# Moving the sparse-attention key transpose from TensorE to VectorE squares and a DRAM round trip, with renumbered transpose-bank uses and reordered PE, ACT and DVE work

A Trainium2 kernel in raw Bass, reviewed for correctness before it was run.

## The reference

~~~python
import math
import jax, jax.numpy as jnp
from jax import lax
import numpy as np
D_MODEL = 1024
BATCH = 1
SEQ = 256
DEPTH = 2
D_MIX = D_MODEL
DIFF_WIDTH = D_MIX // 2
DSA_WIDTH = D_MIX - DIFF_WIDTH
DIFF_HEADS = 4
DIFF_V_DIM = DIFF_WIDTH // DIFF_HEADS
DIFF_QK_DIM = DIFF_V_DIM // 2
DSA_HEADS = 4
DSA_HEAD_DIM = DSA_WIDTH // DSA_HEADS
IDX_HEADS = 8
IDX_DIM = 64
INDEX_TOPK = 256
ROPE_THETA = 500000.0
ROPE_FRACTION = 4
Q_BLOCK = 128
NORM_EPS = 1e-6
SUBLN_EPS = 1e-5
LN_EPS = 1e-6
SPLIT_SIZES = (
    DIFF_WIDTH, DIFF_WIDTH, DIFF_WIDTH, DIFF_WIDTH,
    DSA_WIDTH, DSA_WIDTH, DSA_WIDTH, DSA_WIDTH,
    IDX_HEADS * IDX_DIM, IDX_DIM, IDX_HEADS,
)
N_IN = sum(SPLIT_SIZES)
SPLIT_OFFSETS = [int(o) for o in np.cumsum(SPLIT_SIZES)[:-1]]
kernel_name = 'hybrid_diffattn_dsa_parallel_heads'
def rms_norm(x, w, eps):
    xf = x.astype(jnp.float32)
    y = xf * lax.rsqrt(jnp.mean(xf * xf, axis=-1, keepdims=True) + eps)
    return (y * w.astype(jnp.float32)).astype(x.dtype)
def layer_norm(x, w, b, eps):
    xf = x.astype(jnp.float32)
    mu = jnp.mean(xf, axis=-1, keepdims=True)
    xc = xf - mu
    y = xc * lax.rsqrt(jnp.mean(xc * xc, axis=-1, keepdims=True) + eps)
    return (y * w.astype(jnp.float32) + b.astype(jnp.float32)).astype(x.dtype)
def rope_tables(positions, head_dim):
    rot = head_dim // ROPE_FRACTION
    inv = ROPE_THETA ** (-jnp.arange(0, rot, 2, dtype=jnp.float32) / rot)
    ang = positions.astype(jnp.float32)[:, None] * inv[None, :]
    return jnp.cos(ang), jnp.sin(ang)
def apply_rope(x, cos, sin):
    half = cos.shape[-1]
    shape = (1, x.shape[1]) + (1,) * (x.ndim - 3) + (half,)
    c = cos.reshape(shape)
    s = sin.reshape(shape)
    xf = x.astype(jnp.float32)
    x1 = xf[..., :half]
    x2 = xf[..., half:2 * half]
    out = jnp.concatenate([x1 * c - x2 * s, x2 * c + x1 * s, xf[..., 2 * half:]], axis=-1)
    return out.astype(x.dtype)
def diff_attention(q, k, v, lam):
    b, s, h = q.shape[0], q.shape[1], q.shape[2]
    e = v.shape[-1]
    n_blocks = s // Q_BLOCK
    scale = DIFF_QK_DIM ** -0.5
    qf = q.astype(jnp.float32)
    kf = k.astype(jnp.float32)
    vf = v.astype(jnp.float32)
    kpos = jnp.arange(s)
    def block(i):
        qb = lax.dynamic_slice_in_dim(qf, i * Q_BLOCK, Q_BLOCK, axis=1)
        qpos = i * Q_BLOCK + jnp.arange(Q_BLOCK)
        sc = jnp.einsum('bqhcd,bkhcd->bhcqk', qb, kf) * scale
        causal = kpos[None, :] <= qpos[:, None]
        sc = jnp.where(causal, sc, -jnp.inf)
        p = jax.nn.softmax(sc, axis=-1)
        attn = p[:, :, 0] - lam * p[:, :, 1]
        return jnp.einsum('bhqk,bkhe->bqhe', attn, vf)
    out = lax.map(block, jnp.arange(n_blocks))
    return out.transpose(1, 0, 2, 3, 4).reshape(b, s, h, e)
def dsa_attention(q, k, v, qi, ki, wi):
    b, s, h, d = q.shape
    n_sel = min(INDEX_TOPK, s // 4)
    n_blocks = s // Q_BLOCK
    scale = DSA_HEAD_DIM ** -0.5
    qf = q.astype(jnp.float32)
    kf = k.astype(jnp.float32)
    vf = v.astype(jnp.float32)
    qif = qi.astype(jnp.float32)
    kif = ki.astype(jnp.float32)
    wif = wi.astype(jnp.float32)
    kpos = jnp.arange(s)
    gather = jax.vmap(lambda arr, idx: arr[idx])
    def block(i):
        start = i * Q_BLOCK
        qb = lax.dynamic_slice_in_dim(qf, start, Q_BLOCK, axis=1)
        qib = lax.dynamic_slice_in_dim(qif, start, Q_BLOCK, axis=1)
        wib = lax.dynamic_slice_in_dim(wif, start, Q_BLOCK, axis=1)
        qpos = start + jnp.arange(Q_BLOCK)
        logits = jnp.einsum('bqhd,bkd->bqhk', qib, kif)
        score = jnp.einsum('bqhk,bqh->bqk', jax.nn.relu(logits), wib)
        causal = kpos[None, :] <= qpos[:, None]
        score = jnp.where(causal[None], score, -jnp.inf)
        _, idx = lax.top_k(score, n_sel)
        valid = idx <= qpos[None, :, None]
        k_sel = gather(kf, idx)
        v_sel = gather(vf, idx)
        sc = jnp.einsum('bqhd,bqkhd->bhqk', qb, k_sel) * scale
        sc = jnp.where(valid[:, None], sc, -jnp.inf)
        p = jax.nn.softmax(sc, axis=-1)
        return jnp.einsum('bhqk,bqkhd->bqhd', p, v_sel)
    out = lax.map(block, jnp.arange(n_blocks))
    return out.transpose(1, 0, 2, 3, 4).reshape(b, s, h, d)
def hybrid_layer(x, ropes, pre_w, post_w, w_in, w_out, lq1, lk1, lq2, lk2,
                 subln_w, ikn_w, ikn_b, lambda_init):
    (cos_d, sin_d), (cos_s, sin_s), (cos_i, sin_i) = ropes
    b, s, _ = x.shape
    h = rms_norm(x, pre_w, NORM_EPS)
    proj = jnp.einsum('bsd,dn->bsn', h, w_in)
    dq, dk, dv, dg, sq, sk, sv, sg, iq, ik, iw = jnp.split(proj, SPLIT_OFFSETS, axis=-1)
    dq = apply_rope(dq.reshape(b, s, DIFF_HEADS, 2, DIFF_QK_DIM), cos_d, sin_d)
    dk = apply_rope(dk.reshape(b, s, DIFF_HEADS, 2, DIFF_QK_DIM), cos_d, sin_d)
    dv = dv.reshape(b, s, DIFF_HEADS, DIFF_V_DIM)
    f32 = jnp.float32
    lam = (jnp.exp(jnp.sum(lq1.astype(f32) * lk1.astype(f32)))
           - jnp.exp(jnp.sum(lq2.astype(f32) * lk2.astype(f32))) + lambda_init)
    oa = diff_attention(dq, dk, dv, lam)
    oa = rms_norm(oa, subln_w, SUBLN_EPS) * (1.0 - lambda_init)
    oa = oa.reshape(b, s, DIFF_WIDTH).astype(x.dtype) * jax.nn.silu(dg)
    sq = apply_rope(sq.reshape(b, s, DSA_HEADS, DSA_HEAD_DIM), cos_s, sin_s)
    sk = apply_rope(sk.reshape(b, s, DSA_HEADS, DSA_HEAD_DIM), cos_s, sin_s)
    sv = sv.reshape(b, s, DSA_HEADS, DSA_HEAD_DIM)
    iq = apply_rope(iq.reshape(b, s, IDX_HEADS, IDX_DIM), cos_i, sin_i)
    ik = apply_rope(layer_norm(ik, ikn_w, ikn_b, LN_EPS), cos_i, sin_i)
    iw = iw * (IDX_HEADS ** -0.5 * IDX_DIM ** -0.5)
    ob = dsa_attention(sq, sk, sv, iq, ik, iw)
    ob = ob.reshape(b, s, DSA_WIDTH).astype(x.dtype) * jax.nn.silu(sg)
    mix = jnp.concatenate([oa, ob], axis=-1)
    y = jnp.einsum('bsm,md->bsd', mix, w_out)
    return x + rms_norm(y, post_w, NORM_EPS)
def setup_inputs(seed: int = 0) -> dict:
    key = jax.random.key(seed)
    ks = jax.random.split(key, 14)
    nrm = jax.random.normal
    f32 = jnp.float32
    return {
        'x': nrm(ks[0], (BATCH, SEQ, D_MODEL), f32),
        'positions': jnp.arange(SEQ, dtype=jnp.int32),
        'pre_norm_w': 1.0 + 0.02 * nrm(ks[1], (DEPTH, D_MODEL), f32),
        'post_norm_w': 1.0 + 0.02 * nrm(ks[2], (DEPTH, D_MODEL), f32),
        'w_in': nrm(ks[3], (DEPTH, D_MODEL, N_IN), f32) * D_MODEL ** -0.5,
        'w_out': nrm(ks[4], (DEPTH, D_MIX, D_MODEL), f32) * D_MIX ** -0.5,
        'lambda_q1': 0.1 * nrm(ks[5], (DEPTH, DIFF_QK_DIM), f32),
        'lambda_k1': 0.1 * nrm(ks[6], (DEPTH, DIFF_QK_DIM), f32),
        'lambda_q2': 0.1 * nrm(ks[7], (DEPTH, DIFF_QK_DIM), f32),
        'lambda_k2': 0.1 * nrm(ks[8], (DEPTH, DIFF_QK_DIM), f32),
        'diff_subln_w': 1.0 + 0.02 * nrm(ks[9], (DEPTH, DIFF_V_DIM), f32),
        'idx_k_norm_w': 1.0 + 0.02 * nrm(ks[10], (DEPTH, IDX_DIM), f32),
        'idx_k_norm_b': 0.02 * nrm(ks[11], (DEPTH, IDX_DIM), f32),
    }
def reference(x, positions, pre_norm_w, post_norm_w, w_in, w_out, lambda_q1, lambda_k1,
              lambda_q2, lambda_k2, diff_subln_w, idx_k_norm_w, idx_k_norm_b):
    ropes = (rope_tables(positions, DIFF_QK_DIM),
             rope_tables(positions, DSA_HEAD_DIM),
             rope_tables(positions, IDX_DIM))
    h = x
    for layer in range(DEPTH):
        lambda_init = 0.8 - 0.6 * math.exp(-0.3 * layer)
        h = hybrid_layer(h, ropes, pre_norm_w[layer], post_norm_w[layer], w_in[layer],
                         w_out[layer], lambda_q1[layer], lambda_k1[layer], lambda_q2[layer],
                         lambda_k2[layer], diff_subln_w[layer], idx_k_norm_w[layer],
                         idx_k_norm_b[layer], lambda_init)
    return h
_drawn_inputs = setup_inputs
def setup_inputs(seed=0):
    import zlib
    import numpy as np
    out = dict(_drawn_inputs(seed))
    spreads = {}
    factors = {}
    for name, (base, spread) in spreads.items():
        noise = np.random.default_rng([zlib.crc32(name.encode()), seed]).standard_normal(out[name].shape)
        drawn = base * np.exp(spread * noise) if base else spread * noise
        out[name] = __import__('jax').numpy.asarray(drawn.astype(out[name].dtype))
    for name, factor in factors.items():
        out[name] = (out[name] * factor).astype(out[name].dtype)
    return out
~~~

## The kernel before

This version passed the check below.

Parts that the change does not touch are left out, as marked.

~~~python
from contextlib import ExitStack
import numpy as np
import concourse.bass as bass
from concourse import mybir
F32 = mybir.dt.float32
F32R = mybir.dt.float32r
I32 = mybir.dt.int32
ALU = mybir.AluOpType
ACT = mybir.ActivationFunctionType
AX = mybir.AxisListType
P = 128
DEPTH = 2
SEQ = 256
D_MODEL = 1024
WIDTH = 512
HEADS = 4
E = WIDTH // HEADS
DIFF_QK = E // 2
IDX_HEADS = 8
IDX_DIM = WIDTH // IDX_HEADS
N_IN = 9 * WIDTH + IDX_DIM + IDX_HEADS
TOPK = min(256, SEQ // 4)
ROPE_THETA = 500000.0
ROPE_FRACTION = 4
NORM_EPS, SUBLN_EPS, LN_EPS = 1e-6, 1e-5, 1e-6
BLOCKS = SEQ // P
KT = D_MODEL // P
FIRST_TILES = 2
SINGLE = 4
SPLIT = WIDTH // 2
CUTS = (slice(0, WIDTH), slice(WIDTH, D_MODEL))
LAST_CUTS = (slice(0, WIDTH), slice(WIDTH, WIDTH + SPLIT), slice(WIDTH + SPLIT, D_MODEL))
WARM_UP = 7
HALF = KT // 2
FREQ_AT = DEPTH * KT + DEPTH + BLOCKS
NEG = -1e30
TAKEN = -3e38
TAKEN_ABOVE = -2e38
IQ, MIXED, DG, SG, DQ, DK, SQ, SK, DV, SV = range(10)
PARTS = (8, 9, 3, 7, 0, 1, 4, 5, 2, 6)
TAIL_N = IDX_DIM + IDX_HEADS
CUT = (TAIL_N + WIDTH) // 2
WIDTHS = [CUT if c in (MIXED, DG) else WIDTH for c in range(10)]
CHUNKS = len(WIDTHS)
assert sum(WIDTHS) == N_IN
IN_UNITS = 2 * CHUNKS
UNITS = IN_UNITS + 4
GROUPS = BLOCKS * CHUNKS
RING = 4
assert UNITS % RING == 0
REST = [(c, b) for c in range(2, CHUNKS) for b in range(BLOCKS)]
def order(layer):
    return ([(0, 0), (0, 1), (1, 0), (1, 1)] if layer == 0 else [(0, 0), (1, 0), (0, 1), (1, 1)]) + REST
def place(layer, chunk, b):
    return order(layer).index((chunk, b))
HD = DIFF_QK // ROPE_FRACTION // 2
HS = E // ROPE_FRACTION // 2
NF = HD + HS
PRE_N = FREQ_AT + NF
XT_N = PRE_N + KT * SEQ
ROW = dict(lq1=DIFF_QK, lk1=DIFF_QK, lq2=DIFF_QK, lk2=DIFF_QK, ik_w=IDX_DIM, ik_b=IDX_DIM,
           post=D_MODEL, lam_init=1, one_minus=1)
AT = {}
for _name, _n in ROW.items():
    AT[_name] = (sum(ROW[x] for x in AT), sum(ROW[x] for x in AT) + _n)
ROW_N = sum(ROW.values())
T_IK, T_PD0, T_PD1A, T_SK, T_PD1B = 4, 5, 6, 7, 9
T_MD0, T_MS0, T_MS1 = 10, 11, 12
T_USES = 13
DKS, PS0, MD1S, PS1 = range(3, 7)
LANES = 32
SQUARES = P // LANES
S_IDX, S_DIFF0, S_DIFF1, S_DSA0, S_DSA1 = 0, 6, 8, 12, 13
S_USES = 15
SCORES_IN_O = (2, 3, 8, 9)
SCORES_IN_S = tuple(j for j in range(S_USES) if j not in SCORES_IN_O)
class Count:
    def __init__(self, sem, per_layer, before=0):
        self.sem, self.per_layer, self.before = sem, per_layer, before
    def at(self, layer, n):
        return layer * self.per_layer + (self.before + n)
def build_trunk(nc, x, x_t, rows, w_in, w_out, scratch, out):
    ctx = ExitStack()
    with ctx:
        def sb(name, shape, dt=F32):
            return ctx.enter_context(nc.sbuf_tensor(name, shape, dt))
        def pb(name, shape, dt=F32):
            return ctx.enter_context(nc.psum_tensor(name, shape, dt))
        def sem(name):
            return ctx.enter_context(nc.semaphore(name))
        def count(name, per_layer, before=0):
            return Count(sem(name), per_layer, before)
        raw = sb("w_raw", [P, RING, HALF, WIDTH])
        w_hi = sb("w_hi", [P, RING, HALF, WIDTH], F32R)
# ... lines 95 to 105 left out
        ik2 = sb("ik2", [P, BLOCKS, 2, IDX_DIM])
        iqT = sb("iqT", [P, BLOCKS, HEADS, P])
        ikT = sb("ikT", [P, SEQ])
        dqT = sb("dqT", [P, BLOCKS, HEADS, P])
        dkT = sb("dkT", [P, HEADS, SEQ])
        sqT = sb("sqT", [P, BLOCKS, HEADS, P])
        skT = iqT[:, :, :, :].rearrange("p b f t -> p (b f t)").rearrange("p (f s) -> p f s", f=HEADS)
        xt = sb("xt_pbuf", [P, XT_N])
        pbuf = xt[:, PRE_N:XT_N].rearrange("p (a n) -> p a n", n=WIDTH)
        pT = sb("pT", [P, 3, WIDTH])
        mixn = sb("mixn", [P, 2, WIDTH])
        work = [sb("work0", [P, P]), sb("work1", [P, SEQ])]
# ... lines 118 to 139 left out
        rd, rs = st[:, 154:156], st[:, 156:158]
        squares = mixn[:, :, :].rearrange("p b n -> p (b n)")
        mix_buf, mix_turned = (sqT[:, i, :, :].rearrange("p f t -> p (f t)") for i in range(2))
        prob_buf = {PS0: dkT[:, 0:2, :].rearrange("p f t -> p (f t)"), PS1: dqT[:, :, :, :].rearrange("p b f t -> p (b f t)")}
        A = [pb("bank_a0", [P, WIDTH]), pb("bank_a1", [P, WIDTH])]
        S = [pb("bank_s0", [P, WIDTH]), pb("bank_s1", [P, WIDTH])]
        T = [pb("bank_t0", [P, WIDTH]), pb("bank_t1", [P, WIDTH])]
        O = [pb("bank_o0", [P, WIDTH]), pb("bank_o1", [P, WIDTH])]
        def score_bank(j):
            return O[j % 2] if j in SCORES_IN_O else S[j % 2]
        Y = [A, S]
# ... lines 151 to 172 left out
        out_landed = sem("out_landed")
        t_filled = count("t_filled", T_USES, -T_IK)
        t_drained = count("t_drained", T_USES, -T_IK)
        s_filled = count("s_filled", S_USES)
        s_freed = count("s_freed", S_USES)
        exps_done = count("exps_done", S_USES - S_DIFF0)
        idx_used = count("idx_used", S_DIFF0)
        o_filled = count("o_filled", 4)
        o_squared = count("o_squared", 2)
        x_squared = count("x_squared", 2)
        y_squared = count("y_squared", 2 * BLOCKS)
        mean_ready = count("mean_ready", 2)
        rx_ready = count("rx_ready", 2)
        ry_ready = count("ry_ready", 2)
        ro_ready = count("ro_ready", 2)
        ik_var = count("ik_var", 1)
        ik_rstd = count("ik_rstd", 1)
        ik_ready = count("ik_ready", 1)
        h_hi_done = count("h_hi_done", 4, -4)
        h_lo_done = count("h_lo_done", 4, -4)
        rope_done = count("rope_done", 5)
        iq_filled, iq_copied = sem("iq_filled"), sem("iq_copied")
        iq_squares, iq_landed = sem("iq_squares"), sem("iq_landed")
        dk_squares, dk_put, dk_landed = count("dk_squares", 1), count("dk_put", 16 * SQUARES), count("dk_landed", 16 * BLOCKS)
        dq_squares, sq_squares = count("dq_squares", 1), count("sq_squares", 1)
        iq_put = sem("iq_put")
        dq_put, sq_put = count("dq_put", 16 * SQUARES), count("sq_put", 16 * SQUARES)
        dq_landed, sq_landed = count("dq_landed", 16), count("sq_landed", 16)
        rq_ready = count("rq_ready", BLOCKS)
        prob_squares = count("prob_squares", 2)
        prob_put = {n: count(f"prob_put{n}", 16 * SQUARES) for n in (PS0, PS1)}
        prob_landed = {n: count(f"prob_landed{n}", 16) for n in (PS0, PS1)}
        mix_squares, mix_put, mix_landed = count("mix_squares", 1), count("mix_put", 16 * SQUARES), count("mix_landed", 16)
        mix_split = count("mix_split", 1)
        subln_ready = count("subln_ready", 1)
        combined = count("combined", 3)
        mixn_ready = count("mixn_ready", 4, 2)
        lam_summed = count("lam_summed", 1)
        lam_exped = count("lam_exped", 1)
        y_split = sem("y_split")
        ident_ready = sem("ident_ready")
        neg_half_ready = sem("neg_half_ready")
        causal_ready = sem("causal_ready")
# ... lines 216 to 258 left out
        def _(sp):
            cuts = [0, x_at(1)] + [x_at(FIRST_TILES * q) for q in range(1, 4)] + [XT_N]
            def put(n, buf, written):
                for i in range(SQUARES):
                    to = scratch[n].rearrange("(j r) a (i c) -> i r a j c", j=SQUARES, i=SQUARES)[i]
                    sp.dma_start(to, buf[i * LANES:(i + 1) * LANES, :].rearrange("r (a j c) -> r a j c", j=SQUARES, c=LANES)).then_inc(written, 16)
            def put_probs(layer, n):
                sp.wait_ge(prob_squares.sem, prob_squares.at(layer, 1 if n == PS0 else 2))
                put(n, prob_buf[n], prob_put[n].sem)
            def get_probs(layer, n):
                sp.wait_ge(prob_put[n].sem, prob_put[n].at(layer, 16 * SQUARES))
                sp.wait_ge(o_filled.sem, o_filled.at(layer, 1 if n == PS0 else 2))
                dst = pT[:, 0, :] if n == PS0 else pT[:, 1:3, :].rearrange("p s n -> p (s n)")
                sp.dma_start(dst, scratch[n].rearrange("p a t -> p (a t)")).then_inc(prob_landed[n].sem, 16)
            def get(n, dst, landed):
                sp.dma_start(dst[:, :, :, :].rearrange("p b f t -> p (b f) t"), scratch[n]).then_inc(landed, 16)
            def turned(i):
                sp.dma_start(xt[:, cuts[i]:cuts[i + 1]], x_t[:, cuts[i]:cuts[i + 1]]).then_inc(xt_landed[i], 16)
# ... lines 277 to 292 left out
            for layer in range(DEPTH):
                for u in range(UNITS - RING):
                    if layer and u == 8:
                        sp.wait_ge(iq_squares, 1)
                        put(0, squares, iq_put)
                        sp.wait_ge(iq_put, 16 * SQUARES)
                        get(0, iqT, iq_landed)
                    if u == 13:
                        sp.wait_ge(dq_squares.sem, dq_squares.at(layer, 1))
                        put(1, squares, dq_put.sem)
                    if u == 14:
                        sp.wait_ge(dq_put.sem, dq_put.at(layer, 16 * SQUARES))
                        get(1, dqT, dq_landed.sem)
                    if u == 14:
                        sp.wait_ge(dk_squares.sem, dk_squares.at(layer, 1))
                        put(DKS, squares, dk_put.sem)
                        sp.wait_ge(dk_put.sem, dk_put.at(layer, 16 * SQUARES))
                        for b in range(BLOCKS):
                            sp.dma_start(dkT[:, :, b * P:(b + 1) * P], scratch[DKS][:, b * HEADS:(b + 1) * HEADS, :]).then_inc(dk_landed.sem, 16)
                    if u == 16:
                        sp.wait_ge(sq_squares.sem, sq_squares.at(layer, 1))
                        put(2, squares, sq_put.sem)
                    if u == 17:
                        sp.wait_ge(sq_put.sem, sq_put.at(layer, 16 * SQUARES))
                        get(2, sqT, sq_landed.sem)
                    sp.wait_ge(lo_done.sem, lo_done.at(layer, u + 1))
                    sp.dma_start(unit(raw, u + RING), weights(layer, u + RING)).then_inc(raw_landed[u % RING].sem, 16)
                    if layer == 0 and u == 3:
                        sp.dma_start(prm[:, :], rows[0:1, :].to_broadcast([P, ROW_N])).then_inc(prm_landed.sem, 16)
                for u in range(RING):
                    if u == 0:
                        put_probs(layer, PS0)
                    if u == 1:
                        get_probs(layer, PS0)
                        put_probs(layer, PS1)
                        sp.wait_ge(mix_squares.sem, mix_squares.at(layer, 1))
                        put(MD1S, mix_buf, mix_put.sem)
                        get_probs(layer, PS1)
                    if u == 2:
                        sp.wait_ge(mix_put.sem, mix_put.at(layer, 16 * SQUARES))
                        sp.dma_start(mix_turned, scratch[MD1S].rearrange("p a t -> p (a t)")).then_inc(mix_landed.sem, 16)
                    if layer < DEPTH - 1:
                        sp.wait_ge(lo_done.sem, lo_done.at(layer, UNITS - RING + u + 1))
# ... lines 336 to 346 left out
        def _(pe):
            def turn_x(layer, b):
                for n in range(2):
                    pe.wait_ge(x_ready.sem, x_ready.at(layer, 2 * b + n + 1))
                    pe.wait_ge(t_drained.sem, t_drained.at(layer, 2 * b + n - 1))
                    for k in range(HALF):
                        at = (HALF * n + k) * P
                        mm = pe.transpose(T[n][:, k * P:(k + 1) * P], xres[:, b, at:at + P], ident[:, :])
                    mm.then_inc(t_filled.sem, 1)
            def body(layer):
                def bank_t(j):
                    if layer or j >= T_IK + 2:
                        pe.wait_ge(t_drained.sem, t_drained.at(layer, j - 1))
                    return T[j % 2]
                def bank_s(j):
# ... lines 362 to 369 left out
                def turn(j, parts):
# ... lines 371 to 373 left out
                    mm.then_inc(t_filled.sem, 1)
                def turn_nat(j, slot, rope):
                    pe.wait_ge(rope_done.sem, rope_done.at(layer, rope))
                    for n in range(2):
# ... lines 378 to 476 left out
                def diff_scores(j, b, heads):
                    banks, n = (bank_s(j), bank_s(j + 1)), P * (b + 1)
                    for i, h in enumerate(heads):
                        for m in range(2):
# ... lines 481 to 483 left out
                            if i == len(heads) - 1:
                                mm.then_inc(s_filled.sem, 1)
                def dsa_scores(j, b, heads):
                    bank, n = bank_s(j), P * (b + 1)
                    for i, h in enumerate(heads):
                        mm = pe.matmul(bank[:, i * n:(i + 1) * n], sqT[:, b, h, :],
                                       skT[:, h, 0:n], start=True, stop=True)
                    mm.then_inc(s_filled.sem, 1)
                def turn_probs(j, use, b, heads):
                    n = P * (b + 1)
                    turn(j, [pbuf[:, use % 4, i * n + t * P:i * n + (t + 1) * P] for i in range(heads) for t in range(b + 1)])
# ... lines 495 to 544 left out
                pe.wait_ge(ik_ready.sem, ik_ready.at(layer, 1))
                turn(T_IK, [ik2[:, b, :, :].rearrange("p t d -> p (t d)") for b in range(BLOCKS)])
                first(8)
                pe.wait_ge(t_drained.sem, t_drained.at(layer, T_IK + 1))
                if layer:
                    pe.wait_ge(iq_landed, 16)
# ... lines 551 to 563 left out
                second(12)
                first(13)
                second(13)
                first(14)
                second(14)
                pe.wait_ge(dq_landed.sem, dq_landed.at(layer, dq_landed.per_layer))
                pe.wait_ge(dk_landed.sem, dk_landed.at(layer, dk_landed.per_layer))
                diff_scores(6, 0, range(HEADS))
                diff_scores(8, 1, (0, 1))
                first(15)
                second(15)
                diff_scores(10, 1, (2, 3))
                first(16)
                pe.wait_ge(combined.sem, combined.at(layer, 1))
                turn_probs(T_PD0, 6, 0, HEADS)
                pe.wait_ge(combined.sem, combined.at(layer, 2))
                turn_probs(T_PD1A, 8, 1, 2)
                second(16)
                turn_nat(T_SK, 0, 5)
                first(17)
                pe.wait_ge(t_drained.sem, t_drained.at(layer, T_SK + 2))
                pe.wait_ge(sq_landed.sem, sq_landed.at(layer, sq_landed.per_layer))
                dsa_scores(12, 0, range(HEADS))
                pe.wait_ge(combined.sem, combined.at(layer, 3))
                turn_probs(T_PD1B, 10, 1, 2)
                pe.wait_ge(t_drained.sem, t_drained.at(layer, T_PD0 + 1))
                values(0, 0, v_diff, [[slot(0, h)] for h in range(HEADS)], place(layer, DV, 0) + 1)
                second(17)
                first(18)
                dsa_scores(13, 1, (0, 1))
                dsa_scores(14, 1, (2, 3))
                pe.wait_ge(t_drained.sem, t_drained.at(layer, T_PD1B + 1))
                values(1, 1, v_diff, [[slot(1 + h // 2, 2 * (h % 2) + t) for t in range(2)] for h in range(HEADS)],
                       place(layer, DV, 1) + 1)
                second(18)
                turn_mix(T_MD0, 0, 0)
                first(19)
                second(19)
                pe.wait_ge(prob_landed[PS0].sem, prob_landed[PS0].at(layer, 16))
                values(2, 0, v_dsa, [[slot(0, h)] for h in range(HEADS)], place(layer, SV, 0) + 1)
                pe.wait_ge(t_drained.sem, t_drained.at(layer, T_MD0 + 1))
                out_part(0, 0, 0)
                turn_mix(T_MS0, 0, 2)
                pe.wait_ge(proj_moved.sem, proj_moved.at(layer, GROUPS))
                out_part(0, 0, 1)
                pe.wait_ge(t_drained.sem, t_drained.at(layer, T_MS0 + 1))
                out_part(1, 0, 0)
                pe.wait_ge(prob_landed[PS1].sem, prob_landed[PS1].at(layer, 16))
                values(3, 1, v_dsa, [[slot(1 + h // 2, 2 * (h % 2) + t) for t in range(2)] for h in range(HEADS)],
                       place(layer, SV, 1) + 1)
                out_part(1, 0, 1).then_inc(y_done.sem, 1)
                pe.wait_ge(mix_split.sem, mix_split.at(layer, 1))
                out_part(0, 1, 0).then_inc(out_unit_used.sem, 1)
                turn_mix(T_MS1, 1, 3)
                out_part(0, 1, 1).then_inc(out_unit_used.sem, 1)
                pe.wait_ge(t_drained.sem, t_drained.at(layer, T_MS1 + 1))
                out_part(1, 1, 0).then_inc(out_unit_used.sem, 1)
                if layer < DEPTH - 1:
# ... lines 622 to 630 left out
        def _(act):
            def split_hi(layer, u):
                if u >= RING:
                    v = u - RING
# ... lines 635 to 640 left out
            def x_hi(layer, b):
                for n in range(2):
                    j = 2 * b + n
                    act.wait_ge(t_drained.sem, t_drained.at(layer, j + 1))
                    act.activation(h_hi[:, HALF * n:HALF * (n + 1), b * P:(b + 1) * P],
                                   pT[:, j % 3, :].rearrange("p (k t) -> p k t", k=HALF), ACT.Copy).then_inc(h_hi_done.sem, 1)
            def square_x(layer, b):
                if layer:
# ... lines 649 to 658 left out
            def body(layer):
# ... lines 660 to 681 left out
                    root = {DQ: rd, SQ: rs}.get(chunk, rx)
                    act.activation(dst, bank[:, 0:WIDTHS[chunk]], ACT.Silu if chunk in (DG, SG) else ACT.Copy,
                                   scale=root[:, b:b + 1]).then_inc(proj_moved.sem, 1)
                def relu(j):
                    act.wait_ge(s_filled.sem, s_filled.at(layer, j + 1))
                    if j >= 4:
                        act.wait_ge(idx_used.sem, idx_used.at(layer, j - 3))
                    act.activation(pbuf[:, j % 4, :], score_bank(j)[:, :], ACT.Relu).then_inc(s_freed.sem, 1)
                def exps(j, b, n_rows):
                    n, r = P * (b + 1), 4 * (j % 4)
                    act.wait_ge(s_freed.sem, s_freed.at(layer, j + 1))
                    for i in range(n_rows):
                        terms = pbuf[:, j % 4, i * n:(i + 1) * n]
                        ins = act.activation(terms, terms, ACT.Exp, scale=-1.0,
                                             bias=neg_max[:, r + i:r + i + 1], accum_out=sums[:, r + i:r + i + 1])
                    ins.then_inc(exps_done.sem, 1)
                def square_o(b):
                    act.wait_ge(o_filled.sem, o_filled.at(layer, b + 1))
                    for h in range(HEADS):
                        ins = act.activation(mixn[:, b, h * E:(h + 1) * E], O[b][:, h * E:(h + 1) * E], ACT.Square,
                                             accum_out=ms_o[:, HEADS * b + h:HEADS * b + h + 1])
                    ins.then_inc(o_squared.sem, 1)
                def square_y(b, n):
                    def square(bank, width, total, at=0):
                        act.activation(nat[:, b, n, at:at + width], bank[:, 0:width], ACT.Square, scale=D_MODEL ** -0.5,
                                       accum_out=total).then_inc(y_squared.sem, 1)
                    total = ep[:, 2 * b + n:2 * b + n + 1]
                    if layer == DEPTH - 1 and (b, n) == (1, 1):
                        act.wait_ge(y_split, 1)
                        square(ends[0], SPLIT, total)
                        act.wait_ge(y_done.sem, y_done.at(layer, 2))
                        square(ends[1], SPLIT, last_ms, SPLIT)
                        return
                    if (b, n) == (1, 0):
                        act.wait_ge(out_unit_used.sem, out_unit_used.at(layer, 3))
                    else:
                        act.wait_ge(y_done.sem, y_done.at(layer, b + 1))
                    square(Y[b][n], WIDTH, total)
                act.wait_ge(y_done.sem, y_done.at(layer, 0))
                split_hi(layer, 3)
                if layer == 0:
                    square_x(layer, 0)
                square_x(layer, 1)
                if layer == 0:
                    split_hi(layer, 4)
                    split_hi(layer, 5)
                move(0)
                if layer:
                    x_hi(layer, 1)
                move(1)
                if layer:
                    split_hi(layer, 4)
                move(2)
                if layer:
                    split_hi(layer, 5)
                    split_hi(layer, 6)
                move(3)
                if layer == 0:
                    split_hi(layer, 6)
                split_hi(layer, 7)
                for g in range(4, 8):
                    move(g)
                    split_hi(layer, g + 4)
                relu(0)
                relu(1)
                move(8)
                relu(2)
                relu(3)
                split_hi(layer, 12)
                relu(4)
                relu(5)
                move(9)
                split_hi(layer, 13)
                move(10)
                split_hi(layer, 14)
                move(11)
                act.wait_ge(lam_summed.sem, lam_summed.at(layer, 1))
                act.activation(lam_e, lam_s, ACT.Exp).then_inc(lam_exped.sem, 1)
                split_hi(layer, 15)
                move(12)
                split_hi(layer, 16)
                move(13)
                move(14)
                exps(6, 0, 4)
                exps(7, 0, 4)
                split_hi(layer, 17)
                exps(8, 1, 2)
                exps(9, 1, 2)
                move(15)
                split_hi(layer, 18)
                exps(10, 1, 2)
                exps(11, 1, 2)
                split_hi(layer, 19)
                move(16)
                split_hi(layer, 20)
                exps(12, 0, 4)
                move(17)
                square_o(0)
                split_hi(layer, 21)
                exps(13, 1, 2)
                exps(14, 1, 2)
                square_o(1)
                move(18)
                split_hi(layer, 22)
                move(19)
                split_hi(layer, 23)
                square_y(0, 0)
                square_y(0, 1)
                if layer < DEPTH - 1:
                    act.wait_ge(out_unit_used.sem, out_unit_used.at(layer, 1))
                    split_hi(layer + 1, 0)
                    act.wait_ge(out_unit_used.sem, out_unit_used.at(layer, 2))
                    split_hi(layer + 1, 1)
                    act.wait_ge(out_unit_used.sem, out_unit_used.at(layer, 3))
                    split_hi(layer + 1, 2)
                square_y(1, 0)
                if layer < DEPTH - 1:
                    x_hi(layer + 1, 0)
                square_y(1, 1)
                if layer < DEPTH - 1:
# ... lines 802 to 827 left out
            act.activation(st[:, 77:78], neg_half[:, 0:1], ACT.Silu)
            split_hi(0, 2)
            for layer in range(DEPTH):
                body(layer)
        @block.vector
        def _(dve):
            steps = [0]
            def split_lo(layer, u):
                dve.wait_ge(hi_done.sem, hi_done.at(layer, u + 1))
                dve.tensor_tensor(unit(w_lo, u), unit(raw, u), unit(w_hi, u).bitcast(F32), ALU.subtract).then_inc(lo_done.sem, 1)
            def drain_x(layer, b):
                for n in range(2):
# ... lines 840 to 843 left out
                    w = pre[:, layer, HALF * n:HALF * (n + 1)][:, :, None].to_broadcast([P, HALF, P])
                    dve.tensor_tensor(pT[:, j % 3, :].rearrange("p (k t) -> p k t", k=HALF),
                                      T[j % 2][:, :].rearrange("p (k t) -> p k t", k=HALF), w, ALU.mult).then_inc(t_drained.sem, 1)
                for n in range(2):
                    j = 2 * b + n
# ... lines 849 to 852 left out
            def body(layer):
# ... lines 854 to 859 left out
                def link(ins):
                    mark(ins)
                    settle()
                def drain(j, dst, scale=None):
                    dve.wait_ge(t_filled.sem, t_filled.at(layer, j + 1))
                    if scale is None:
                        ins = dve.tensor_copy(dst, T[j % 2][:, 0:dst.free_size()])
                    else:
                        ins = dve.tensor_scalar(dst, T[j % 2][:, :], scale, None, ALU.mult)
                    ins.then_inc(t_drained.sem, 1)
                def drain_pair(j, dst, scale=None):
                    for n in range(2):
                        drain(j + n, dst[:, 2 * n:2 * n + 2, :].rearrange("p f t -> p (f t)"), scale)
                def turn_squares(slot, rope, done):
                    dve.wait_ge(rope_done.sem, rope_done.at(layer, rope))
                    dve.transpose(squares, nat[:, slot, :, :].rearrange("p b n -> p (b n)")).then_inc(done, 1)
                def turn_probs(n, use):
                    dve.wait_ge(exps_done.sem, exps_done.at(layer, use + 1 - S_DIFF0))
                    probs = pbuf[:, 0, :] if n == PS0 else pbuf[:, 1:3, :].rearrange("p s n -> p (s n)")
                    dve.transpose(prob_buf[n], probs).then_inc(prob_squares.sem, 1)
                def drain_mix(j, dst_hi, dst_lo, b, weight=None):
# ... lines 881 to 886 left out
                    else:
                        link(dve.tensor_scalar(dst_hi[part], src, weight, None, ALU.mult))
                        ins = dve.scalar_tensor_tensor(out=dst_lo[part], in0=src, scalar=weight, in1=dst_hi[part].bitcast(F32),
                                                       op0=ALU.mult, op1=ALU.subtract)
                    ins.then_inc(t_drained.sem, 1)
                def turn_mix():
                    dve.wait_ge(mixn_ready.sem, mixn_ready.at(layer, 2))
# ... lines 894 to 944 left out
                def choose(b, rounds):
                    for _ in range(rounds):
                        link(dve.max(top8[:, :], work[b][:, :]))
                        link(dve.match_replace(work[b][:, :], top8[:, :], work[b][:, :], TAKEN))
                def mask_unchosen(b):
                    link(dve.tensor_scalar(work[b][:, :], work[b][:, :], TAKEN_ABOVE, NEG, ALU.is_gt, ALU.mult))
                    if b == 0:
                        link(dve.tensor_tensor(work[b][:, :], work[b][:, :], causal[:, P:SEQ], ALU.min))
                def mask_scores(j, b, n_rows, mask):
                    dve.wait_ge(s_filled.sem, s_filled.at(layer, j + 1))
                    if j in (10, 11):
                        dve.wait_ge(t_filled.sem, t_filled.at(layer, T_PD0 + 1))
                    n, r = P * (b + 1), 4 * (j % 4)
                    for i in range(n_rows):
# ... lines 959 to 1007 left out
                def residual(b):
                    dve.wait_ge(y_read.sem, y_read.at(layer, b + 1))
                    dve.wait_ge(ry_ready.sem, ry_ready.at(layer, b + 1))
                    for part in (LAST_CUTS if layer == DEPTH - 1 and b == 1 else CUTS):
                        dve.scalar_tensor_tensor(out=xres[:, b, part], in0=y_w[:, b, part], scalar=ry[:, b:b + 1],
                                                 in1=xres[:, b, part], op0=ALU.mult, op1=ALU.add).then_inc(x_ready.sem, 1)
                split_lo(layer, 3)
                if layer:
                    drain_x(layer, 1)
                split_lo(layer, 4)
                split_lo(layer, 5)
                split_lo(layer, 6)
                dve.wait_ge(prm_landed.sem, prm_landed.at(layer, 16))
                lam_a, lam_b = pbuf[:, 0, 0:DIFF_QK], pbuf[:, 0, DIFF_QK:2 * DIFF_QK]
                mark(dve.tensor_tensor_reduce(lam_a, param("lq1"), param("lk1"), 1.0, 0.0, ALU.mult, ALU.add, lam_s[:, 0:1]))
                dve.tensor_tensor_reduce(lam_b, param("lq2"), param("lk2"), 1.0, 0.0, ALU.mult, ALU.add, lam_s[:, 1:2]).then_inc(lam_summed.sem, 1)
                split_lo(layer, 7)
                if layer:
                    turn_squares(0, 1, iq_squares)
                split_lo(layer, 8)
                index_key()
                if layer == 0:
# ... lines 1030 to 1033 left out
                if layer == 0:
                    drain(T_IK, ikT[:, :])
                split_lo(layer, 9)
                if layer:
                    drain(T_IK, ikT[:, :])
                split_lo(layer, 10)
                split_lo(layer, 11)
                if layer == 0:
                    dve.wait_ge(causal_ready, 1)
# ... lines 1043 to 1045 left out
                index_sum(3, 1, (1, 3))
                split_lo(layer, 12)
                index_sum(4, 1, (4, 6))
                index_sum(5, 1, (5, 7))
                if layer:
                    dve.wait_ge(iq_put, 16 * SQUARES)
                turn_squares(1, 2, dq_squares.sem)
                choose(0, 4)
                split_lo(layer, 13)
                choose(0, 4)
                mask_unchosen(0)
                dve.wait_ge(dq_put.sem, dq_put.at(layer, 16 * SQUARES))
                turn_squares(0, 3, dk_squares.sem)
                split_lo(layer, 14)
                choose(1, 3)
                split_lo(layer, 15)
                choose(1, 2)
                split_lo(layer, 16)
                mask_scores(6, 0, 4, causal[:, P:SEQ])
                mask_scores(7, 0, 4, causal[:, P:SEQ])
                mask_scores(8, 1, 2, causal[:, :])
                mask_scores(9, 1, 2, causal[:, :])
                dve.wait_ge(lam_exped.sem, lam_exped.at(layer, 1))
                link(dve.tensor_tensor(neg_lam, lam_e[:, 1:2], lam_e[:, 0:1], ALU.subtract))
                link(dve.tensor_tensor(neg_lam, neg_lam, param("lam_init"), ALU.subtract))
                combine(6, 0, HEADS, 0)
                dve.wait_ge(dk_put.sem, dk_put.at(layer, 16 * SQUARES))
                turn_squares(1, 4, sq_squares.sem)
                combine(8, 1, 2, 0)
                split_lo(layer, 17)
                choose(1, 2)
                drain(T_PD0, pT[:, 0, :])
                mask_scores(10, 1, 2, causal[:, :])
                mask_scores(11, 1, 2, causal[:, :])
                drain(T_PD1A, pT[:, 1, :])
                choose(1, 1)
                drain_pair(T_SK, skT)
                combine(10, 1, 2, 2)
                split_lo(layer, 18)
                mask_scores(12, 0, 4, work[0][:, :])
                drain(T_PD1B, pT[:, 2, :])
                mask_unchosen(1)
                turn_probs(PS0, 12)
                split_lo(layer, 19)
                mask_scores(13, 1, 2, work[1][:, :])
                mask_scores(14, 1, 2, work[1][:, :])
                gate_diff(0)
                split_lo(layer, 20)
                turn_probs(PS1, 14)
                dve.wait_ge(subln_ready.sem, subln_ready.at(layer, 1))
                gate_diff(1)
                turn_mix()
                drain_mix(T_MD0, m_hi, m_lo, 0, subln)
                split_lo(layer, 21)
                gate_dsa(0)
                split_lo(layer, 22)
                drain_mix(T_MS0, h_hi, h_lo, 0)
                split_lo(layer, 23)
                split_mix()
                gate_dsa(1)
                weight_y(0)
                residual(0)
                drain_mix(T_MS1, h_hi, h_lo, 1)
                if layer < DEPTH - 1:
                    split_lo(layer + 1, 0)
                    split_lo(layer + 1, 1)
                    drain_x(layer + 1, 0)
                weight_y(1)
                if layer < DEPTH - 1:
                    split_lo(layer + 1, 2)
                residual(1)
                assert steps[0] == DVE_STEPS, steps[0]
# ... lines 1118 to 1145 left out
            low(lambda ring: piece(ring, 1, 1), hi_done.sem, 2, lo_done.sem)
            split_lo(0, 2)
            for layer in range(DEPTH):
                body(layer)
# ... lines 1150 to 1261 left out
DVE_STEPS = 81
POOL_STEPS = 22
def kernel(x, positions, pre_norm_w, post_norm_w, w_in, w_out, lambda_q1, lambda_k1, lambda_q2, lambda_k2,
# ... lines 1265 to 1284 left out
    args = [nc.dram_tensor(f"in_{name}", a.shape, mybir.dt.from_np(a.dtype), kind="ExternalInput").ap() for name, a in arrays.items()]
    result = nc.dram_tensor("out", (1, SEQ, D_MODEL), F32, kind="ExternalOutput").ap()
    scratch = [nc.dram_tensor(f"turned{i}", (P, HEADS if i in (PS0, MD1S) else BLOCKS * HEADS, P), F32).ap() for i in range(PS1 + 1)]
# ... lines 1288 to 1291 left out
~~~

## The change

The roped SK chunk used to be turned on TensorE through two T-bank uses and drained by VectorE. It now follows the path already used for DK: VectorE transposes 32×32 squares into `squares`, SP writes them to a new scratch tensor `SKS`, and two DMAs read them back turned into `skT`. The T uses drop from 13 to 11, and TensorE loses eight transposes in its busy tail. The sparse score matmuls, their masks and exponentials are moved later so that the round trip hides behind projection and value matmuls.

~~~diff
--- before.py
+++ after.py
@@ -63,12 +63,12 @@
 AT = {}
 for _name, _n in ROW.items():
     AT[_name] = (sum(ROW[x] for x in AT), sum(ROW[x] for x in AT) + _n)
 ROW_N = sum(ROW.values())
-T_IK, T_PD0, T_PD1A, T_SK, T_PD1B = 4, 5, 6, 7, 9
-T_MD0, T_MS0, T_MS1 = 10, 11, 12
-T_USES = 13
-DKS, PS0, MD1S, PS1 = range(3, 7)
+T_IK, T_PD0, T_PD1A, T_PD1B = 4, 5, 6, 7
+T_MD0, T_MS0, T_MS1 = 8, 9, 10
+T_USES = 11
+DKS, SKS, PS0, MD1S, PS1 = range(3, 8)
 LANES = 32
 SQUARES = P // LANES
 S_IDX, S_DIFF0, S_DIFF1, S_DSA0, S_DSA1 = 0, 6, 8, 12, 13
 S_USES = 15
@@ -193,8 +193,9 @@
         rope_done = count("rope_done", 5)
         iq_filled, iq_copied = sem("iq_filled"), sem("iq_copied")
         iq_squares, iq_landed = sem("iq_squares"), sem("iq_landed")
         dk_squares, dk_put, dk_landed = count("dk_squares", 1), count("dk_put", 16 * SQUARES), count("dk_landed", 16 * BLOCKS)
+        sk_squares, sk_put, sk_landed = count("sk_squares", 1), count("sk_put", 16 * SQUARES), count("sk_landed", 16 * BLOCKS)
         dq_squares, sq_squares = count("dq_squares", 1), count("sq_squares", 1)
         iq_put = sem("iq_put")
         dq_put, sq_put = count("dq_put", 16 * SQUARES), count("sq_put", 16 * SQUARES)
         dq_landed, sq_landed = count("dq_landed", 16), count("sq_landed", 16)
@@ -308,8 +309,14 @@
                         put(DKS, squares, dk_put.sem)
                         sp.wait_ge(dk_put.sem, dk_put.at(layer, 16 * SQUARES))
                         for b in range(BLOCKS):
                             sp.dma_start(dkT[:, :, b * P:(b + 1) * P], scratch[DKS][:, b * HEADS:(b + 1) * HEADS, :]).then_inc(dk_landed.sem, 16)
+                    if u == 18:
+                        sp.wait_ge(sk_squares.sem, sk_squares.at(layer, 1))
+                        put(SKS, squares, sk_put.sem)
+                        sp.wait_ge(sk_put.sem, sk_put.at(layer, 16 * SQUARES))
+                        for b in range(BLOCKS):
+                            sp.dma_start(skT[:, :, b * P:(b + 1) * P], scratch[SKS][:, b * HEADS:(b + 1) * HEADS, :]).then_inc(sk_landed.sem, 16)
                     if u == 16:
                         sp.wait_ge(sq_squares.sem, sq_squares.at(layer, 1))
                         put(2, squares, sq_put.sem)
                     if u == 17:
@@ -578,19 +585,18 @@
                 turn_probs(T_PD0, 6, 0, HEADS)
                 pe.wait_ge(combined.sem, combined.at(layer, 2))
                 turn_probs(T_PD1A, 8, 1, 2)
                 second(16)
-                turn_nat(T_SK, 0, 5)
                 first(17)
-                pe.wait_ge(t_drained.sem, t_drained.at(layer, T_SK + 2))
-                pe.wait_ge(sq_landed.sem, sq_landed.at(layer, sq_landed.per_layer))
-                dsa_scores(12, 0, range(HEADS))
                 pe.wait_ge(combined.sem, combined.at(layer, 3))
                 turn_probs(T_PD1B, 10, 1, 2)
                 pe.wait_ge(t_drained.sem, t_drained.at(layer, T_PD0 + 1))
                 values(0, 0, v_diff, [[slot(0, h)] for h in range(HEADS)], place(layer, DV, 0) + 1)
                 second(17)
                 first(18)
+                pe.wait_ge(sq_landed.sem, sq_landed.at(layer, sq_landed.per_layer))
+                pe.wait_ge(sk_landed.sem, sk_landed.at(layer, sk_landed.per_layer))
+                dsa_scores(12, 0, range(HEADS))
                 dsa_scores(13, 1, (0, 1))
                 dsa_scores(14, 1, (2, 3))
                 pe.wait_ge(t_drained.sem, t_drained.at(layer, T_PD1B + 1))
                 values(1, 1, v_diff, [[slot(1 + h // 2, 2 * (h % 2) + t) for t in range(2)] for h in range(HEADS)],
@@ -696,8 +702,9 @@
                                              bias=neg_max[:, r + i:r + i + 1], accum_out=sums[:, r + i:r + i + 1])
                     ins.then_inc(exps_done.sem, 1)
                 def square_o(b):
                     act.wait_ge(o_filled.sem, o_filled.at(layer, b + 1))
+                    act.wait_ge(sk_put.sem, sk_put.at(layer, 16 * SQUARES))
                     for h in range(HEADS):
                         ins = act.activation(mixn[:, b, h * E:(h + 1) * E], O[b][:, h * E:(h + 1) * E], ACT.Square,
                                              accum_out=ms_o[:, HEADS * b + h:HEADS * b + h + 1])
                     ins.then_inc(o_squared.sem, 1)
@@ -773,14 +780,14 @@
                 exps(11, 1, 2)
                 split_hi(layer, 19)
                 move(16)
                 split_hi(layer, 20)
-                exps(12, 0, 4)
                 move(17)
                 square_o(0)
-                split_hi(layer, 21)
+                exps(12, 0, 4)
                 exps(13, 1, 2)
                 exps(14, 1, 2)
+                split_hi(layer, 21)
                 square_o(1)
                 move(18)
                 split_hi(layer, 22)
                 move(19)
@@ -1076,21 +1083,22 @@
                 choose(1, 2)
                 drain(T_PD0, pT[:, 0, :])
                 mask_scores(10, 1, 2, causal[:, :])
                 mask_scores(11, 1, 2, causal[:, :])
+                dve.wait_ge(sq_put.sem, sq_put.at(layer, 16 * SQUARES))
+                turn_squares(0, 5, sk_squares.sem)
                 drain(T_PD1A, pT[:, 1, :])
                 choose(1, 1)
-                drain_pair(T_SK, skT)
                 combine(10, 1, 2, 2)
                 split_lo(layer, 18)
+                mask_unchosen(1)
+                drain(T_PD1B, pT[:, 2, :])
+                split_lo(layer, 19)
                 mask_scores(12, 0, 4, work[0][:, :])
-                drain(T_PD1B, pT[:, 2, :])
-                mask_unchosen(1)
-                turn_probs(PS0, 12)
-                split_lo(layer, 19)
                 mask_scores(13, 1, 2, work[1][:, :])
                 mask_scores(14, 1, 2, work[1][:, :])
                 gate_diff(0)
+                turn_probs(PS0, 12)
                 split_lo(layer, 20)
                 turn_probs(PS1, 14)
                 dve.wait_ge(subln_ready.sem, subln_ready.at(layer, 1))
                 gate_diff(1)
~~~

## The check

The check is the build for the chip, then a run in the instruction-level simulator with its race detector on. The run must end, and the outputs must be finite and agree with the reference within bounds. The ways it can end:

A. it passes
B. a data race: two accesses to the same memory (SBUF, PSUM or DRAM) that nothing orders, a PSUM bank conflict among them
C. a semaphore race: a wait that different increments can meet, or an increment or clear that is not ordered with a wait and can change what the wait sees
D. deadlock or hang: instructions wait on each other for ever, whether the build finds the cycle, the simulator stops, or the run times out
E. NaN or inf turns up in an output or on the way
F. wrong values: finite, but they differ from the reference by more than the check allows
G. a read of memory that was never written or still holds another tile's data, or an access out of bounds
H. the build refuses the kernel: no space, an operand or instruction that the hardware rules do not allow, or a check of the builder such as low-precision accumulation
I. the chip stops the program with an error

## The review, before the run

**T banks.** `T_USES` is now 11 and the offset is -4. The uses are IK 4, PD0 5, PD1A 6, PD1B 7, MD0 8, MS0 9 and MS1 10.
- Every surviving use keeps its parity, so it keeps its bank.
- PD1B (T[1]) waits `t_drained.at(layer, 6)`, which is PD0 drained. MD0 (T[0]) waits for PD1A.
- PE fills and DVE drains in the same order.
- In layer 1, `turn_x` waits for 6, and MS1 is the seventh drain on T[0]. PE has already waited for `T_MS1 + 1`, which is 7. `drain_x` j=0 waits for 8 fills, and layer 0 gives 7. Safe.

**`squares` (= `mixn`).** Only DVE's `sq_put` wait lets the SK transpose overwrite the SQ squares; it is present.
- The next writer is ACT's `square_o`. `values(0, 0, ...)` now runs before PE's `sq_landed` wait, and `o_filled` does not cover the SK put.
- The added `act.wait_ge(sk_put.sem, ...)` covers both puts, because `sk_squares` follows DVE's wait on `sq_put`.
- `gate_diff(0)` follows `ro_ready`, hence `square_o(0)`. Safe.

**`nat` slot 0.** DVE reads it after `rope_done` 5. The next writer is `square_y(0, ·)` after `y_done`. PE gets there only after `sk_landed`, which follows `sk_squares`. Safe.

**`skT` (= `iqT`).** A DMA now writes it, where DVE did before.
- The last index scores read `iqT` on PE. SP waits `sk_squares`; by then DVE has passed `mask_scores(11)`, which waits for s_filled 12. Safe.
- Layer 1's `get(0, iqT, ...)` waits `iq_squares`. DVE issues that after layer 0's `mask_scores(14)`, which waited for scores 14. Safe.

**Scratch and layout.** `SKS` = 4 gets the (128, 8, 128) shape. PS0 = 5 and MD1S = 6 keep 4 groups, and PS1 = 7 keeps 8. The slices `skT[:, :, b*P:(b+1)*P]` and `scratch[SKS][:, b*HEADS:...]` are both [128, 4, 128], as for `dkT`.

**Counts.** `sk_put` gets 4×16 = 64 per layer and `sk_landed` 2×16 = 32. Both are waited for in full. Layer 0's ACT waits are ordered before layer 1's puts.

**pbuf.** 
- Mask 12 rewrites slot 0 after `drain(T_PD1A)`, so PE has read use 8.
- Mask 14 rewrites slot 2 after `drain(T_PD1B)`, so PE has read use 10.
- `turn_probs(PS0, 12)` moves later, but slot 0 is not rewritten in between by visible code.

**PSUM O and S.** `values(0, ...)` now precedes `dsa_scores(12)`. Scores 8 and 9 in O are still retired: PE waits `combined` 3, and DVE reaches that after masks 8 to 11. Scores 14 reuse S[0] after mask 12.

**Same-engine DVE order.** `mask_unchosen(1)` follows all 3+2+2+1 choose rounds and is linked before mask 13. No linked step is added or lost, so `DVE_STEPS` 81 holds.

**Deadlock.** 
- ACT blocks in `square_o(0)` on `sk_put`. That needs SP at u=18, which needs split_lo 17, and DVE's SK transpose, which needs rope 5 (after `move(15)`), PD0, scores 10 and 11, and `sq_put`. All lie before ACT's block.
- PE waits `sk_landed` after first(18), which needs split_lo 18 and move(16). Both are free of PE's later work.
- DVE reaches mask 12 after split_lo 19, whose split_hi 19 ACT issued earlier. Exps 12 to 14 need only the masks.
- `gate_diff(0)` needs `square_o(0)`, now ahead of the exps. `values(1, ...)` needs move(17), which follows second(17). No cycle.

**Numerics.** fp32 moves replace fp32 transposes, with no scale dropped.

**Least trust.** The `mixn` hand-over among DVE, SP and ACT deserves the least. Next come the parts not shown: Pool's order around rope 5, and whether `gate_diff` borrows pbuf slot 0.

Chances: A 81%, B 7%, C 2%, D 4%, E 1%, F 2%, G 1%, H 2%, I 0%.

Forecast: A

## The result

The version passed the check. It also gave the right result on a Trainium2 chip.

## An earlier try

An earlier version of this change failed with a data race:

~~~text
RaceCondition: Single-core race (core 0)
WRITE(mixn) without proper synchronization with prior op READ(mixn) that updates sk_put to 16, but this WRITE only waited on sk_put >= 0. The prior op is SDMA packets on HWDGE queue of SP (qSPDynamicHW) engines 0,1,2,3,4,5,6,7,8,9,10,11,12,13,14,15 (#49 on engine 0).
Prior Instruction I-126 :  SP DMACopy wait:S[sk_squares]>=1 out=[dt.float32@turned4_set:[[128, 256], [32768, 4], [1, 32]]] in=[dt.float32@mixn_set:[[1024, 32], [32, 32], [1, 32]]] queue=qSPDynamicHW mode=Copy oob_is_err=True cce_op=AluOpType.bypass single_packet=False ant_dge_precooked=False  update:S[sk_put]+=16
Current Instruction I-2275 : ACT Activation wait:S[o_filled]>=1 out=[dt.float32@mixn_set:[[1024, 128], [1, 128]], dt.float32@st_set+16:[[160, 128], [1, 1]]] in=[dt.float32@bank_o0_set:[[512, 128], [1, 128]], 0, 1, 0] func=ActivationFunctionType.Square 
~~~

From that version to this one:

~~~diff
--- before.py
+++ after.py
@@ -697,18 +697,19 @@
                     n, r = P * (b + 1), 4 * (j % 4)
                     act.wait_ge(s_freed.sem, s_freed.at(layer, j + 1))
                     for i in range(n_rows):
                         terms = pbuf[:, j % 4, i * n:(i + 1) * n]
                         ins = act.activation(terms, terms, ACT.Exp, scale=-1.0,
                                              bias=neg_max[:, r + i:r + i + 1], accum_out=sums[:, r + i:r + i + 1])
                     ins.then_inc(exps_done.sem, 1)
                 def square_o(b):
                     act.wait_ge(o_filled.sem, o_filled.at(layer, b + 1))
+                    act.wait_ge(sk_put.sem, sk_put.at(layer, 16 * SQUARES))
                     for h in range(HEADS):
                         ins = act.activation(mixn[:, b, h * E:(h + 1) * E], O[b][:, h * E:(h + 1) * E], ACT.Square,
                                              accum_out=ms_o[:, HEADS * b + h:HEADS * b + h + 1])
                     ins.then_inc(o_squared.sem, 1)
                 def square_y(b, n):
                     def square(bank, width, total, at=0):
                         act.activation(nat[:, b, n, at:at + width], bank[:, 0:width], ACT.Square, scale=D_MODEL ** -0.5,
                                        accum_out=total).then_inc(y_squared.sem, 1)
                     total = ep[:, 2 * b + n:2 * b + n + 1]
~~~

## Which parts matter

Each of these was run through the same check:

- the change without its part at lines 593 to 700 (from `dsa_scores(13, 1, (0, 1))`) of the kernel before: failed with a data race ("RaceCondition: Single-core race (core 0) / READ(iqT) without proper synchronization with prior op WRITE(iqT) that updates sk_landed to 16, but this READ only waited on sk_landed >= 0. The prior op is SDMA packets on HWDGE queue of SP (qSPDynamicHW) engines 0,1,2,3,4,5,6,7,8,9,10,11,12,13,14,15 (#53 on engine 0). / Prior Instruction I-131 :  SP DMACopy wait:S[sk_put]>=64 out=[dt.float32@iqT_set:[[1024, 128], [256, 4], [1, 128]]] in=[dt.float32@turned4_set:[[1024, 128], [128, 4], [1, 128]]] queue=qSPDynamicHW mode=Copy oob_is_err=True cce_op=AluOpType.bypa")

## Why

The riskiest place is `squares`, which is `mixn`. DVE writes the SK squares there, SP reads them in four DMAs, and ACT then overwrites the buffer in `square_o`.

`o_filled` does not cover SP's reads. Before `values(0, 0, ...)` PE waits `combined.at(layer, 3)`. DVE reaches that after `turn_squares(0, 5, sk_squares.sem)`, so the DVE write is finished, but nothing there says that SP has read the squares. In the version before, PE waited `sq_landed` ahead of `values(0, 0, ...)`, so `o_filled` covered the put in use then. That wait now stands after `first(18)`.

The added `act.wait_ge(sk_put.sem, sk_put.at(layer, 16 * SQUARES))` closes the gap. The earlier try differs only by this line, and it decides the matter. Its Activation waited only `S[o_filled]>=1`, and the detector reported "this WRITE only waited on sk_put >= 0" against an SP DMACopy from `mixn`. The wait covers the SQ put as well, since DVE waits the full `sq_put` before it writes the SK squares. Without that DVE wait, the SK squares could overwrite SQ squares that SP is still reading (not run).

The second place is `skT`, a view of `iqT`. SP's two DMAs now write it and PE reads it. `pe.wait_ge(sk_landed.sem, sk_landed.at(layer, sk_landed.per_layer))` before `dsa_scores(12, ...)` orders the two. The run without the part at lines 593 to 700 failed with "READ(iqT) ... only waited on sk_landed >= 0". By its line range that part holds the two PE waits, `dsa_scores(12, ...)` and the `square_o` wait together. The message singles out `sk_landed`; it says nothing about `sq_landed` taken alone.

The DMAs cannot overwrite `iqT` while the index scores still read it. SP waits `sk_squares`, and DVE signals that after `mask_scores(11, ...)`, which waits for `s_filled` 12. PE issues its index scores before that.

Counts: `sk_put` rises 4 × 16 = 64 per layer, and SP waits for all 64 before it reads the scratch back. The tool shows `wait:S[sk_put]>=64` on that DMA. `sk_landed` rises 2 × 16 = 32, and PE waits for 32. The printed patterns also agree: the read of `turned4` steps 128 per head, and the write into `iqT` steps 256 per head.

The T-bank renumbering keeps parity: PD1B 9 to 7, MD0 10 to 8, MS0 11 to 9, MS1 12 to 10. `T_USES` falls by the two removed uses, which matches the removed `turn_nat` and `drain_pair`. Keeping 13 would have left layer 1's waits two counts too high (not run).

There is no cycle. In program order ACT blocks in `square_o(0)` after `move(17)`. SP's SK put at u = 18 needs `split_lo(17)` and the DVE transpose. That transpose needs rope 5, the PD0 fill, scores 10 and 11, and `sq_put`, and these rest on ACT work placed before the block.

The evidence does not settle whether every reordering on DVE and ACT was needed, or what a smaller set of waits would allow.

## On a chip

The version also gave the right result on a Trainium2 chip, so the values are settled for that run, though one right run does not exercise every timing. The scratch round trip rests on full semaphore counts: the Trainium skill's "DMA: Bandwidth & Descriptors" says that a DMA reading an earlier DMA's bytes is ordered only by the earlier one's full completion count, and the code waits for all 64.

## The review in hindsight

The forecast was right. The deciding step was on `squares`: "`values(0, 0, ...)` now runs before PE's `sq_landed` wait, and `o_filled` does not cover the SK put", followed by the finding that the added `sk_put` wait covers both puts. The earlier try failed at exactly that place, and the review had named the `mixn` hand-over as least trusted.

There is one small flaw. The `skT` section treats the readers before the DMA and the writer in the next layer. PE's `sk_landed` wait appears under `nat` slot 0, under counts ("Both are waited for in full") and in the deadlock item, but it is not named anywhere as the ordering of the read straight after the DMA. The run with a part left out lacked this wait and three other lines, and its message names `sk_landed`, so the wait deserved a line of its own.

## What to carry to other kernels

When a transfer moves from an engine to a DMA, list every later writer of the DMA's source and every reader of its destination, and find for each what orders it after that DMA, as the waits on `sk_put` and `sk_landed` do here. A semaphore from another engine may prove that the buffer was filled without proving that the DMA has read it. When a wait moves later in one engine's program, look for signals downstream of its old place that used to carry its guarantee to other engines.
